# A change to a kernel

A Trainium2 kernel in raw Bass. Each change is traced through the code before it is run; then its result is given, and at the end why.

## The inputs

From the reference program:

~~~python
D_MODEL = 1024
BATCH = 1
SEQ = 512
DEPTH = 1
GRID_W = 64
CTX_LEN = 256
H_RET = 4
RET_DK = 128
RET_DV = 128
RET_W = H_RET * RET_DV
H_GDN = 4
GDN_DK = 128
GDN_DV = 128
GDN_W = H_GDN * GDN_DV
SHORT_CONV = 3
CHUNK = 128
ROPE_BASE = 10000.0
N_STATE = 2 * RET_W + 2 * GDN_W + 4 * H_GDN
N_QUERY = 2 * RET_W + 2 * GDN_W + 2 * D_MODEL
N_IN = N_STATE + N_QUERY
N_EXPERTS = 64
TOP_K = 8
N_GROUPS = 8
TOPK_GROUPS = 4
D_EXPERT = 256
D_SHARED = 256
ROUTED_SCALE = 2.5
EXPERT_BLOCK = 128
EPS = 1e-6
D_MIX = D_MODEL
CONV_CH = D_MIX // 2
CONV_WIDTH = 31
N_HEADS = 8
HEAD_DIM = (D_MIX - CONV_CH) // N_HEADS
ATTN_W = N_HEADS * HEAD_DIM
NA_ROWS = 8
NA_COLS = 16
QB_W = 16
KB_W = 32
N_EXPERTS_2 = 16
D_EXPERT_2 = 2048
EC_FACTOR = 2
N_MOD = 6
NEG_INF = -1e30
W_IN_COLS = 2 * CONV_CH + 3 * ATTN_W
_drawn_inputs = setup_inputs
def setup_inputs(seed=0):
    out = dict(first_inputs(seed))
    for name, value in second_inputs(seed + 1).items():
        if name != "x":
            out[name + "_2"] = value
    return out
def setup_inputs(seed=0):
    import zlib
    import numpy as np
    out = dict(_drawn_inputs(seed))
    spreads = {}
    factors = {'norm_mix_post': 3.65,
     'norm_ffn_post': 5.486,
     'ret_gn_w': 4.362,
     'gdn_norm_w': 4.1,
     'ctx_2': 3.268,
     'b_mod_2': 4.5,
     'norm_mix_g_2': 8.0,
     'conv_b_2': 8.0,
     'conv_ln_g_2': 8.0,
     'conv_ln_b_2': 8.0,
     'rpb_2': 8.0,
     'norm_ffn_g_2': 8.0}
    for name, (base, spread) in spreads.items():
        noise = np.random.default_rng([zlib.crc32(name.encode()), seed]).standard_normal(out[name].shape)
        drawn = base * np.exp(spread * noise) if base else spread * noise
        out[name] = jnp.asarray(drawn.astype(out[name].dtype))
    for name, factor in factors.items():
        out[name] = (out[name] * factor).astype(out[name].dtype)
    return out
~~~

## The kernel

This version passes the check below. Parts that the changes do not touch are left out, as marked.

~~~python
from contextlib import ExitStack
import concourse.bass as bass
import numpy as np
from concourse import mybir
ALU = mybir.AluOpType
ACT = mybir.ActivationFunctionType
F32 = mybir.dt.float32
I32 = mybir.dt.int32
U32 = mybir.dt.uint32
AX = mybir.AxisListType.X
EPS = 1e-6
NX, NC = 4, 2
# ... lines 13 to 50 left out
    cols, at = {}, 0
# ... lines 52 to 57 left out
class Signal:
    def __init__(self, sem, unit):
        self.sem, self.unit, self.n, self.table, self.total = sem, unit, 0, {}, None
    def up(self, *step):
        self.n += self.unit
        assert self.total is None or self.n <= self.table[step], (step, self.n)
        if self.total is None:
            self.table[step] = self.n
        return self.sem, self.unit
    def at(self, *step):
        return self.sem, self.table[step] if self.total is not None else 0
    def now(self):
        return self.sem, self.n
    def end(self):
        return self.sem, self.total
class Signals:
    def __init__(self, nc, ctx):
        self.nc, self.ctx, self.by = nc, ctx, {}
    def __call__(self, name, unit=1):
        if name not in self.by:
            self.by[name] = Signal(self.ctx.enter_context(self.nc.semaphore(name)), unit)
        return self.by[name]
    def dma(self, name):
        return self(name, 16)
# ... lines 82 to 89 left out
        self.arena, self.at, self.hi = arena, lo, hi
# ... lines 91 to 103 left out
class Kernel:
    W = 53100
    def __init__(self, nc, ctx, I, out):
        self.nc, self.I, self.out = nc, I, out
        self.S = Signals(nc, ctx)
        self.arena = ctx.enter_context(nc.sbuf_tensor("arena", [128, self.W], F32))
        self.ps = [ctx.enter_context(nc.psum_tensor(f"b{i}", [128, 512], F32)) for i in range(8)]
# ... lines 111 to 122 left out
        ar = self.area(self.base1)
        self.HT = ar(8 * 768).rearrange("p (k n) -> p k n", k=8)
        self.keep1 = ar.at
# ... lines 126 to 133 left out
        self.slotd = dram("slotd", [128, 130], I32)
    def area(self, lo, hi=None):
        return Area(self.arena, lo, hi or self.W)
# ... lines 137 to 140 left out
class Norm:
    def __init__(self, K, name, tiles, bufs, trash, ssc, dstT, banks):
        self.K, self.name, self.tiles, self.bufs, self.trash = K, name, tiles, bufs, trash
        self.ssc, self.dstT, self.banks = ssc, dstT, banks
        S = K.S
        self.mm, self.dve, self.act, self.pool = S("norm_mm"), S("norm_dve"), S("norm_act"), S("norm_pool")
# ... lines 147 to 154 left out
    def scale(self, e, i):
        n, nb, r = self.name, len(self.bufs), self.ssc[:, i:i + 1]
        src, A, _, _ = self.tiles[i]
# ... lines 158 to 167 left out
    def transpose(self, e, i):
        n, nb, N = self.name, len(self.bufs), len(self.banks)
        e.wait_ge(*self.pool.at(n, i))
        for half in range(2):
            before = 2 * i + half - N
            if before >= 0:
                e.wait_ge(*(self.dve if before % 2 else self.act).at(n, "out", before // 2))
            for q in range(4):
                x = e.transpose(self.bank(i, half)[:, hs(q)], self.bufs[i % nb][:, hs(half * 4 + q)], self.K.ident)
            x.then_inc(*self.mm.up(n, i, half))
# ... lines 178 to 206 left out
    def done(self, e):
        self.out(e, len(self.tiles) - 1)
class Rows:
    def __init__(self, K, name, rows, gains, banks):
        self.K, self.name, self.rows, self.gains, self.banks = K, name, rows, gains, banks
        S = K.S
        self.mm, self.dve, self.act = S("rows_mm"), S("rows_dve"), S("rows_act")
    def spread(self, e, n):
        N = len(self.banks)
        _, j, sel, _, _ = self.rows[n]
# ... lines 217 to 226 left out
        dst, _, _, gain, _ = self.rows[n]
# ... lines 228 to 232 left out
    def take_dve(self, e, n):
        dst, _, _, gain, plus = self.rows[n]
        if gain is not None:
            for h in range(2):
                cs = slice(h * 512, (h + 1) * 512)
                e.wait_ge(*self.mm.at(self.name, n, h))
                e.scalar_tensor_tensor(out=dst[:, cs], in0=self.K.ps[self.banks[(2 * n + h) % len(self.banks)]][:, :],
                                       scalar=plus, in1=self.gains[:, gain, cs],
                                       op0=ALU.add, op1=ALU.mult).then_inc(*self.dve.up(self.name, n, h))
    def done(self, e):
        for n, row in enumerate(self.rows):
            last = all((r[3] is None) != (row[3] is None) for r in self.rows[n + 1:])
            if last:
                e.wait_ge(*(self.act if row[3] is None else self.dve).at(self.name, n, 1))
def first_rows(K):
    S, C, I, ps, msb = K.S, K.C, K.I, K.ps, K.msb
    ar = K.area(K.keep1)
# ... lines 250 to 255 left out
    came_w = [S.dma(f"modw{k}") for k in range(8)]
    came_c, came_c2, came_b, came_const = S.dma("cvec"), S.dma("cvec2"), S.dma("modb"), S.dma("consts")
    came_gain, came_x, came_cx = S.dma("gains"), S.dma("x"), S.dma("cx")
    mm, dve, act_ = S("first_mm"), S("first_dve"), S("first_act")
    rows = Rows(K, "first", [(S1c, 0, "selc", None, 0.0), (A1c, 1, "selc", 0, 1.0),
                             (S1x, 0, "selx", None, 0.0), (A1x, 1, "selx", 0, 1.0)], gains, range(3, 8))
    hb = [ring[0][:, i * 1024:(i + 1) * 1024] for i in range(3)]
    norm = Norm(K, "mix1", [(K.X[:, i, :], A1x, S1x, i * 128) if i < 4 else (cx[:, i - 4, :], A1c, S1c, i * 128)
                            for i in range(6)], hb, ring[1][:, 0:1024], ss, K.HT, range(8))
    K.norm1 = norm
# ... lines 266 to 323 left out
def projections(K):
    S, C, I, ps, HT = K.S, K.C, K.I, K.ps, K.HT
    ar = K.area(K.keep1)
    K.FM = FM = ar(12 * 772).rearrange("p (b n) -> p b n", b=12)
    K.RK = RK = ar(3072).rearrange("p (t n) -> p t n", t=6)
    K.RV = RV = ar(3072).rearrange("p (t n) -> p t n", t=6)
    K.RQ = RQ = ar(2048).rearrange("p (t n) -> p t n", t=4)
    K.GAB = GAB = ar(96).rearrange("p (t n) -> p t n", t=6)
    K.keep2 = ar.at
    wab = ar(128).rearrange("p (k n) -> p k n", k=8)
    cw = ar(36).rearrange("p (b n) -> p b n", b=12)
    wr = [ar(4096).rearrange("p (k n) -> p k n", k=8) for _ in range(2)]
    cv = [ar(772), ar(772)]
    lgs = K.tiny(24)
    K.lg, K.alog, K.dtb = lgs[:, 0:8], lgs[:, 8:16], lgs[:, 16:24]
    came_w = [S.dma("win0"), S.dma("win1")]
    came_ab, came_cw, came_lg = S.dma("wab"), S.dma("convw"), S.dma("decays")
    mm, dve, act_, pool_ = S("proj_mm"), S("proj_dve"), S("proj_act"), S("proj_pool")
    K.proj_act, K.proj_dve, K.proj_pool, K.came_lg = act_, dve, pool_, came_lg
    SC = 128.0 ** -0.5
    groups = [("ab", 0, GAB[:, t, :], t, "A" if t % 2 == 0 else "V") for t in range(6)]
    for ci, (kind, b0) in enumerate((("g", 0), ("v", 4), ("q", 8)), 1):
# ... lines 346 to 348 left out
    for ci, (kind, M, tiles) in enumerate((("rk", RK, 6), ("rv", RV, 6), ("rq", RQ, 4)), 4):
        groups += [(kind, ci, M[:, t, :], t, "A") for t in range(tiles)]
    of = lambda ci: [i for i, g in enumerate(groups) if g[1] == ci]
    by = lambda i: act_ if groups[i][4] == "A" else dve
    chunk = {1: 2, 2: 3, 3: 5, 4: 0, 5: 1, 6: 4}
# ... lines 354 to 358 left out
        for ci in range(1, 7):
# ... lines 360 to 365 left out
        for i, (kind, ci, dst, where, _) in enumerate(groups):
# ... lines 367 to 380 left out
    def width(i):
        kind, where = groups[i][0], groups[i][3]
        return 16 if kind == "ab" else where[2] if kind in "gvq" else 512
    def take_act(e, i):
        e.wait_ge(*mm.at(i))
        e.activation(groups[i][2], ps[i % 8][:, 0:width(i)], ACT.Copy,
                     scale=SC if groups[i][0] == "rk" else 1.0).then_inc(*act_.up("out", i))
    def take_dve(e, i):
        e.wait_ge(*mm.at(i))
        e.tensor_copy(groups[i][2], ps[i % 8][:, 0:width(i)]).then_inc(*dve.up("out", i))
# ... lines 391 to 415 left out
            e.tensor_scalar(mid, src[:, 1:n - 1], cw[:, b, 1:2], None, ALU.mult).then_inc(*dve.up("tap", b, 0))
# ... lines 417 to 430 left out
    K.proj_last = {kind: of(ci)[-1] for ci, kind in ((4, "rk"), (5, "rv"), (6, "rq"))}
    K.rope_k = Rope(K, "k", RK)
    K.rope_q = Rope(K, "q", RQ)
# ... lines 434 to 436 left out
        C, S = K.C, K.S
# ... lines 438 to 450 left out
        e.tensor_tensor(self.t2, self.t2, u[0], ALU.add).then_inc(*v.up(n, "done"))
# ... lines 452 to 458 left out
        S, I = K.S, K.I
        self.K, self.mring = K, mring
# ... lines 461 to 466 left out
        self.mm, self.dve = S("modrow_mm"), S("modrow_dve")
# ... lines 468 to 477 left out
        _, bm, _, b, dst = self.blocks[j]
# ... lines 479 to 508 left out
def by_heads(K):
    S, FM, ps = K.S, K.FM, K.ps
    ar = K.area(K.keep2)
    ar(128), ar(36)
    K.KT = KT = ar(3072).rearrange("p (h n) -> p h n", h=4)
    K.QT = QT = ar(2048).rearrange("p (h n) -> p h n", h=4)
    K.KM = KM = ar(3072).rearrange("p (t n) -> p t n", t=6)
    K.VM = VM = ar(3072).rearrange("p (t n) -> p t n", t=6)
    K.keep3 = ar.at
# ... lines 518 to 520 left out
    SC = 128.0 ** -0.5
    mm, dve, act_, pool_ = S("heads_mm"), S("heads_dve"), S("heads_act"), S("heads_pool")
    K.heads_mm, K.heads_dve, K.heads_act, K.heads_pool = mm, dve, act_, pool_
    col = lambda t: 1 + 128 * t if t < 4 else 515 + 128 * (t - 4)
    groups = [("v", t) for t in range(6)] + [("k", t) for t in range(6)] + [("q", t) for t in range(4)]
# ... lines 526 to 528 left out
    by = lambda i: act_ if i % 2 == 0 else dve
# ... lines 530 to 533 left out
        for i, (kind, t) in enumerate(groups):
# ... lines 535 to 549 left out
        kind, t = groups[i]
        if kind in dst:
            return dst[kind][:, t, :], ps[i % 7][:, :]
        return dstT[kind][:, :, t * 128:(t + 1) * 128], heads(ps[i % 7][:, :])
    def act(e):
        e.wait_ge(*K.proj_dve.end())
        for i in range(len(groups)):
            if i == N_TM:
                for name, r in (("k", rk), ("q", rq)):
                    e.wait_ge(*dve.at("sum", name))
                    e.activation(r, r, ACT.Sqrt, bias=K.eps, scale=1.0).then_inc(*act_.up("sqrt", name))
            if i % 2 == 0:
                o, s = target(i)
                e.wait_ge(*mm.at(i))
                e.activation(o, s, ACT.Copy).then_inc(*act_.up("out", i))
# ... lines 565 to 576 left out
    def dve_(e):
        e.wait_ge(*K.proj_act.end())
# ... lines 579 to 587 left out
    def pool(e):
        e.wait_ge(*mm.at(N_TM - 1))
        e.wait_ge(*K.proj_act.end())
# ... lines 591 to 598 left out
        e.wait_ge(*K.rope_k.v.at("k", "done"))
# ... lines 600 to 603 left out
def all_of(e, *signals):
    for s in signals:
        e.wait_ge(*s.end())
def retention(K):
    S, C, ps = K.S, K.C, K.ps
# ... lines 609 to 617 left out
    ar = K.area(K.keep3)
    QS = [ar(512), ar(512)]
    K.keep4 = ar.at
    ra = K.area(K.R0, K.R0 + 4096)
    K.RO = RO = ra(2048).rearrange("p (t n) -> p t n", t=4)
    K.GO = ra(2048).rearrange("p (t n) -> p t n", t=4)
# ... lines 624 to 626 left out
    K.LA = LA = K.tiny(48).rearrange("p (t n) -> p t n", t=6)
    K.BE = BE = K.tiny(48).rearrange("p (t n) -> p t n", t=6)
# ... lines 629 to 631 left out
    mm, dve, act_, pool_ = S("ret_mm"), S("ret_dve"), S("ret_act"), S("ret_pool")
    K.ret = (mm, dve, act_, pool_)
    orders = ((4, 5, 0, 1, 2, 3), (5, 4, 3, 2, 1, 0))
    T = [("kt", t) for t in range(6)] + [("qt", t) for t in range(4)]
    groups = T + [("scan", s, d) for s in range(5) for d in range(2)]
# ... lines 637 to 650 left out
    def pe(e):
        all_of(e, K.heads_dve, K.heads_act)
        e.wait_ge(*K.rope_q.v.at("q", "done"))
# ... lines 654 to 682 left out
    def act(e):
        all_of(e, K.heads_mm, K.heads_dve, K.rope_q.v)
        e.wait_ge(*K.came_lg.at())
        for h in range(4):
            e.activation(DT[:, h, :], C["dist"], ACT.Exp, scale=lg[:, h:h + 1]).then_inc(*act_.up("dt", h))
            e.activation(tmpd[:, h, :], C["dist"], ACT.Exp, scale=lg[:, 4 + h:5 + h]).then_inc(*act_.up("tmpd", h))
        for h in range(8):
            e.activation(QD[:, h, :], C["row1" if h < 4 else "row128"], ACT.Exp, scale=lg[:, h:h + 1]).then_inc(*act_.up("qd", h))
        e.wait_ge(*dve.at("kd"))
        e.activation(KD, KD, ACT.Exp).then_inc(*act_.up("kd"))
        e.activation(CD, lg, ACT.Exp, scale=128.0).then_inc(*act_.up("cd"))
        for i, g in enumerate(T):
            if i % 2 == 0:
                e.wait_ge(*mm.at(*g))
                dst = (RKT if g[0] == "kt" else RQT)[:, :, g[1] * 128:g[1] * 128 + 128]
                e.activation(dst, heads(bank[g][:, :]), ACT.Copy).then_inc(*act_.up("out", g))
# ... lines 699 to 702 left out
        e.activation(w1, w1, ACT.Exp, scale=-1.0).then_inc(*act_.up("exp"))
        e.activation(alog, alog, ACT.Exp).then_inc(*act_.up("alog"))
        for t in range(4):
            e.wait_ge(*mm.at("o", t))
            e.activation(RO[:, t, :], bank["o", t][:, :], ACT.Copy).then_inc(*act_.up("o", t))
# ... lines 708 to 712 left out
        e.tensor_tensor(DT, DT, per_col(C["up"], 4), ALU.mult).then_inc(*dve.up("dt", 0))
# ... lines 714 to 782 left out
def delta_rule(K):
    S, C, ps = K.S, K.C, K.ps
# ... lines 785 to 793 left out
    rows = ModRows(K, mring, gw(512))
    mm, dve, act_, pool_ = S("gdn_mm"), S("gdn_dve"), S("gdn_act"), S("gdn_pool")
    K.gdn = (mm, dve, act_, pool_)
    K.modrows = rows
# ... lines 798 to 826 left out
    order = [(n, u) for tick in range(ticks) for n, ph in under_way(tick) for u in uses(n, ph)]
    bank = {x: ps[i % 7] for i, x in enumerate(order)}
    before = {x: order[i - 7] for i, x in enumerate(order) if i >= 7}
# ... lines 830 to 942 left out
    def act_phase(e, n, ph):
        s, d, t = units[n]
        B = sets[n % 3]
        if ph == 0:
# ... lines 947 to 952 left out
            e.activation(B["A"], B["A"], ACT.Exp, scale=-1.0).then_inc(*act_.up(n, "A"))
            e.activation(B["ET"], B["ET"], ACT.Exp).then_inc(*act_.up(n, "ET"))
            e.activation(B["neg"][:, 0:4], B["neg"][:, 0:4], ACT.Exp).then_inc(*act_.up(n, "tail"))
        elif ph == 2:
            e.wait_ge(*mm.at(n, "T"))
            e.activation(B["AT"], bank[n, "T"][:, :], ACT.Copy).then_inc(*act_.up(n, "T"))
        elif ph < 15 and ph % 2 and ph > 1:
            u = ("P", ph // 2)
            e.wait_ge(*mm.at(n, u))
            e.activation(B["A"], bank[n, u][:, :], ACT.Copy).then_inc(*act_.up(n, u))
        elif ph == 15:
            e.wait_ge(*mm.at(n, "W"))
            e.activation(B["wT"], bank[n, "W"][:, :], ACT.Copy, scale=-1.0).then_inc(*act_.up(n, "W"))
        elif ph == 17 and t < 4 and first[t] == n:
            e.wait_ge(*mm.at(n, "O"))
            e.activation(GO[:, t, :], bank[n, "O"][:, :], ACT.Copy).then_inc(*act_.up(n, "O"))
# ... lines 969 to 978 left out
        be = BE[:, t, d * 4:d * 4 + 4]
# ... lines 980 to 989 left out
                e.tensor_scalar(B["A"][:, hs(h)], p[:, hs(h)], B["g"][:, h:h + 1], 0.0, ALU.subtract, ALU.max).then_inc(*dve.up(n, "A", h))
# ... lines 991 to 996 left out
                e.scalar_tensor_tensor(out=B["A"][:, hs(h)], in0=bank[n, "K"][:, hs(h)], scalar=be[:, h:h + 1], in1=B["A"][:, hs(h)],
                                       op0=ALU.mult, op1=ALU.mult).then_inc(*dve.up(n, "K"))
# ... lines 999 to 1029 left out
                    e.tensor_copy(S_[d], p[:, :]).then_inc(*dve.up(n, "S"))
# ... lines 1031 to 1034 left out
                    e.tensor_tensor(S_[d], S_[d], p[:, :], ALU.add).then_inc(*dve.up(n, "S"))
# ... lines 1036 to 1079 left out
def mixer_out(K):
# ... lines 1081 to 1089 left out
    wr = [ar(4096) for _ in range(3)]
# ... lines 1091 to 1108 left out
    came_gnw, came_x, came_gain, came_rows = S.dma("gnw"), S.dma("xagain"), S.dma("gainsout"), S.dma("rows2")
    came_w = [S.dma(f"wout{i}") for i in range(3)]
# ... lines 1111 to 1141 left out
    def sp(e):
# ... lines 1143 to 1145 left out
        for n in range(10):
# ... lines 1147 to 1150 left out
            e.dma_start(wr[n % 3], chunks[n]).then_inc(*came_w[n % 3].up(n))
# ... lines 1152 to 1155 left out
        e.dma_start(wr[1], I["w_in_2"][3]).then_inc(*came_w[1].up("k"))
        e.wait_ge(*mm.at("mt", 3, 1))
        e.dma_start(gains, I["gains"]).then_inc(*came_gain.up("out"))
# ... lines 1159 to 1164 left out
        for t in range(4):
            if t == 3:
                e.wait_ge(*mm.at("wo", 3, 0))
                e.dma_start(wr[2], I["w_in_2"][4]).then_inc(*came_w[2].up("v"))
            e.wait_ge(*norm.pool.at("ffn1", t))
            e.dma_start(K.h2d[t * 128:(t + 1) * 128, :], norm.bufs[t]).then_inc(*kept.up(t))
    def pe(e):
        all_of(e, *K.gdn[1:])
        all_of(e, K.modrows.dve)
        for i, g in enumerate(groups):
# ... lines 1175 to 1177 left out
            if g[0] == "gate":
                _, n, t = g
                if t == 0:
                    e.wait_ge(*came_w[n % 3].at(n))
# ... lines 1182 to 1191 left out
            elif g[0] in ("ro", "go"):
                kind, t, c = g
                if (t, c) == (0, 0):
                    n = 6 if kind == "ro" else 7
                    e.wait_ge(*came_w[n % 3].at(n))
# ... lines 1197 to 1241 left out
    def wo(e, t):
        for c in range(2):
            e.wait_ge(*came_w[(8 + c) % 3].at(8 + c))
# ... lines 1245 to 1248 left out
    def context(e, kind, i):
        p = ps[(4, 5, 0, 1)[i] if kind == "k" else 2 + i]
        if i == 0:
            e.wait_ge(*came_w[1 if kind == "k" else 2].at(kind))
# ... lines 1253 to 1267 left out
    def act(e):
        all_of(e, *K.gdn)
        for n in range(6):
# ... lines 1271 to 1274 left out
            if n == 1:
                e.wait_ge(*dve.at("sums"))
                e.activation(r2, r2, ACT.Sqrt, bias=K.eps, scale=1.0 / 128).then_inc(*act_.up("sqrt", 2))
                e.activation(r3, r3, ACT.Sqrt, bias=K.eps, scale=1.0 / 128).then_inc(*act_.up("sqrt", 3))
        for kind, dst in (("ryt", RYT), ("gyt", GYT)):
            for t in (0, 2):
                e.wait_ge(*mm.at(kind, t))
                e.activation(dst[:, :, hs(t)], heads(bank[kind, t][:, :]), ACT.Copy).then_inc(*act_.up(kind, t))
        for t in range(4):
            e.wait_ge(*mm.at("mt", t, 0))
            e.activation(MT[:, 0:4, hs(t)], heads(bank["mt", t, 0][:, :]), ACT.Copy).then_inc(*act_.up("mt", t, 0))
# ... lines 1286 to 1290 left out
        for t in range(4):
            O = GT[:, t, 0:1024]
            for c in range(2):
                e.wait_ge(*mm.at("wo", t, c))
                e.activation(O[:, c * 512:(c + 1) * 512], ps[2 * t + c][:, :], ACT.Copy).then_inc(*act_.up("wo", t, c))
# ... lines 1296 to 1299 left out
            e.activation(ssm[:, t:t + 1], ssm[:, t:t + 1], ACT.Sqrt, bias=K.eps, scale=1.0 / 1024).then_inc(*act_.up("rms", t))
# ... lines 1301 to 1322 left out
    def take(e, kind, i):
        e.wait_ge(*mm.at(kind, i))
        if kind == "k":
            e.activation(KFc[:, i, :], ps[(4, 5, 0, 1)[i]][:, 0:256], ACT.Copy).then_inc(*act_.up(kind, i))
        else:
            e.activation(VTc[:, i, :], ps[2 + i][:, :], ACT.Copy).then_inc(*act_.up(kind, i))
    def dve_(e):
# ... lines 1330 to 1370 left out
        e.wait_ge(*came_gain.at("out"))
# ... lines 1372 to 1418 left out
BLOCKS = 64 + RANKS2
MORE = 56
def experts(K):
# ... lines 1422 to 1452 left out
    E0, GI, WS, xr = later(160), later(160), later(160), later(512)
# ... lines 1454 to 1471 left out
    blocks = [(w, b) for w, r in enumerate(ranks, 1) for b in ((r, 64 + r) if r < RANKS2 else (r,))]
    N = len(blocks)
    last_of = {w: i for i, (w, _) in enumerate(blocks)}
    def place_of(w):
        return w % 3 if w else 2
    def load(e, w):
        if w:
            ex = 0 if isinstance(e, Count) else e.value_load(ERK.bitcast(I32)[0:1, ranks[w - 1]:ranks[w - 1] + 1], min_val=0, max_val=63)
# ... lines 1480 to 1490 left out
    def sp(e):
        e.wait_ge(*K.mix[0].at("k", 3))
        K.rows_first2.done(e)
# ... lines 1494 to 1496 left out
        K.norm2.done(e)
# ... lines 1498 to 1503 left out
        e.dma_start(K.ovd[0:1, :], NOV.bitcast(I32)[0:1, :]).then_inc(*came_ov.up(0))
        e.dma_start(K.ovd[1:1 + MORE, :].rearrange("e o -> o (e)"), EXI.bitcast(I32)[0:1, :]).then_inc(*came_ov.up(1))
# ... lines 1506 to 1508 left out
    def pe(e):
        K.norm2.done(e)
# ... lines 1511 to 1625 left out
    def act(e):
        K.norm2.done(e)
# ... lines 1628 to 1642 left out
        e.activation(WS, ps[7][:, 0:160], ACT.Copy).then_inc(*act_.up("ws"))
        e.wait_ge(*act_.now())
        ov_act(e)
        for i in range(N + 1):
# ... lines 1647 to 1651 left out
            if i > 0:
# ... lines 1653 to 1656 left out
                if q == 0:
                    e.wait_ge(o["end"], 16)
                b = blocks[q][1]
                e.activation(Y[q % 4], ps[4 + q % 2][:, :], ACT.Copy, scale=WS[:, b:b + 1]).then_inc(*act_.up("y", q))
            if i < N:
                e.wait_ge(*mm.at("hidT", i))
                e.activation(HDT[i % 2], ps[2 + i % 2][:, 0:128], ACT.Copy).then_inc(*act_.up("hidT", i))
    def shared_act1(e, n):
# ... lines 1665 to 1671 left out
        e.activation(up, p[:, :, 1, :], ACT.Copy).then_inc(*act_.up("s_up", n))
    def shared_act2(e, n):
        e.wait_ge(*mm.at("s_hidT", n))
        e.activation(HST[n % 2], ps[2][:, 0:256], ACT.Copy).then_inc(*act_.up("s_hidT", n))
    def shared_act3(e, n):
        e.wait_ge(*mm.at("s_dn", n))
        e.wait_ge(*(began[n % 2].at(n - 2) if n >= 2 else zeroed.at()))
        for c in range(2):
            e.activation(SY[n % 2][:, c * 512:(c + 1) * 512], ps[3 + c][:, :], ACT.Copy).then_inc(*act_.up("s_y", n, c))
# ... lines 1681 to 1738 left out
    def place(e):
# ... lines 1740 to 1756 left out
        e.tensor_copy(POS.bitcast(I32), ps[6][:, 0:256].rearrange("p (t n) -> p t n", t=4)).then_inc(*dve.up("POSi"))
        e.wait_ge(*dve.now())
        e.tensor_scalar(Qi.bitcast(I32), POS.bitcast(I32), 6, None, ALU.logical_shift_right).then_inc(*dve.up("Qi"))
        e.wait_ge(*dve.now())
        e.tensor_copy(QF, Qi.bitcast(I32)).then_inc(*dve.up("QF"))
        e.tensor_copy(POS, ps[6][:, 0:256].rearrange("p (t n) -> p t n", t=4)).then_inc(*dve.up("POSd"))
        e.wait_ge(*mm.at("ranks"))
        e.tensor_copy(ERK.bitcast(I32)[0:1, 0:64], ps[5][0:1, 64:128]).then_inc(*dve.up("erk"))
# ... lines 1765 to 1768 left out
        e.scalar_tensor_tensor(out=D, in0=ps[7][:, 128:192], scalar=float(BLOCKS), in1=CAPB, op0=ALU.add, op1=ALU.subtract).then_inc(*dve.up("D", 0))
        e.tensor_scalar(NOV.bitcast(I32), ps[7][:, 192:193], 1.0, None, ALU.max).then_inc(*dve.up("nov"))
# ... lines 1771 to 1788 left out
        e.tensor_copy(SLi.bitcast(I32), SLf).then_inc(*dve.up("slot", 2))
        e.wait_ge(*dve.now())
        e.tensor_scalar(Pi.bitcast(I32), SLi.bitcast(I32), 8, None, ALU.logical_shift_right).then_inc(*dve.up("Pi"))
        e.tensor_scalar(Bi.bitcast(I32), SLi.bitcast(I32), 255, None, ALU.bitwise_and).then_inc(*dve.up("Bi"))
        e.wait_ge(*dve.now())
        e.tensor_copy(Pf, Pi.bitcast(I32)).then_inc(*dve.up("Pf"))
        e.tensor_copy(Bf, Bi.bitcast(I32)).then_inc(*dve.up("Bf"))
        e.wait_ge(*dve.now())
        e.wait_ge(*mm.at("whose"))
        e.tensor_scalar(EXI.bitcast(I32)[0:1, :], ps[5][0:1, 128:128 + MORE], 63.0, None, ALU.min).then_inc(*dve.up("exi"))
# ... lines 1799 to 1809 left out
        e.scalar_tensor_tensor(out=GI.bitcast(I32), in0=ps[6][:, 0:160], scalar=C["below"], in1=E0, op0=ALU.add, op1=ALU.add).then_inc(*dve.up("slots"))
    def dve_(e):
        K.norm2.done(e)
# ... lines 1813 to 1816 left out
        place(e)
# ... lines 1818 to 1831 left out
    def gather(e, i):
        if i < N:
# ... lines 1834 to 1836 left out
            e.indirect_dma_start(XG[i % 4], None, K.h2d2, off(GI.bitcast(U32)[:, b:b + 1]), bounds_check=1023,
                                 oob_is_err=False).then_inc(*came_xg[i % 4].up(i))
    def pool(e):
        K.norm2.done(e)
# ... lines 1841 to 1854 left out
        for i in range(N):
# ... lines 1856 to 1860 left out
            e.indirect_dma_start(K.yd[i % 2], off(GI.bitcast(U32)[:, b:b + 1]), Y[i % 4], None, bounds_check=1023,
                                 oob_is_err=False, compute_op=ALU.add).then_inc(*yout[i % 4].up(i))
    o = {n: S("o_" + n).sem for n in ("idx", "w", "xg", "xt", "xc", "gu", "si", "hm", "ht", "hc", "dn", "yc", "yw", "free", "end")}
    came_ov = S.dma("ovn")
    pdump = K.tiny(1)
    gcol, wcol = K.tiny(1), K.tiny(1)
    xtr, hd, hdt, yb = XGT[0], HD[0], HDT[0], Y[0]
    def more(e):
        all_of(e, came_ov)
        return e.value_load(K.ovd[0:1, 0:1], min_val=1, max_val=MORE)
    def ov_sp(e):
        if isinstance(e, Count):
            load(e, 2)
            return
        n = more(e)
# ... lines 1876 to 1886 stand in the diff
            e.wait_ge(o["free"], i * 16 + 16)
            e.dma_start(GUB[0], I["w_gu"][bass.ds(ex, 1)][0]).then_inc(o["w"], 16)
            e.dma_start(DNB[0], I["w_dn"][bass.ds(ex, 1)][0]).then_inc(o["w"], 16)
            e.wait_ge(o["free"], i * 16 + 32)
            e.dma_start(gcol.bitcast(I32), K.slotd[:, bass.ds(i + 2, 1)], allow_slow_non_contiguous=True).then_inc(o["idx"], 16)
            e.dma_start(wcol.bitcast(I32), K.slotd[:, bass.ds(i + 66, 1)], allow_slow_non_contiguous=True).then_inc(o["idx"], 16)
        e.dma_start(K.ovd[64:65, :], K.ovd[0:1, :]).then_inc(o["end"], 16)
        e.wait_ge(o["end"], 48)
    def ov_pool(e):
        if isinstance(e, Count):
            return
        with e.Fori(0, more(e)) as i:
            e.wait_ge(o["idx"], i * 32 + 32)
            e.tensor_tensor(pdump, C["below"], C["below"], ALU.add)
            e.drain()
            e.indirect_dma_start(xr, None, K.h2d2, off(gcol.bitcast(U32)), bounds_check=1023, oob_is_err=False).then_inc(o["xg"], 16)
# ... lines 1903 to 1905 left out
            e.indirect_dma_start(K.yd[0], off(gcol.bitcast(U32)), yb, None, bounds_check=1023, oob_is_err=False,
# ... lines 1907 to 1932 left out
    def ov_dve(e):
        if isinstance(e, Count):
            return
        with e.Fori(0, more(e)) as i:
# ... lines 1937 to 1943 left out
            e.tensor_scalar(yb, ps[4][:, :], wcol, None, ALU.mult).then_inc(o["yc"], 1)
# ... lines 1945 to 1949 left out
            e.activation(hd, ps[0][:, 0:128], ACT.Silu).then_inc(o["si"], 1)
    K.moe = (mm, dve, act_, pool_, *yout)
    return pe, dve_, act, pool, sp
def combine(K):
    S, ps, X = K.S, K.ps, K.X
    at = K.area(K.keep1 + 8192)
    YA, YB = [at(1024) for _ in range(4)], [at(1024) for _ in range(4)]
    trash, trash2 = at(1024), at(1024)
    tile = [K.yd[i].rearrange("(t p h) d -> t p (h d)", t=4, h=2) for i in range(2)]
    ss2 = K.ss2
# ... lines 1960 to 1966 stand in the diff
            for i, Y in ((0, YA), (1, YB)):
                e.dma_start(Y[t], tile[i][t]).then_inc(*came_y[2 * t + i].up("y", t))
    def begin(e):
        e.wait_ge(*came_y[0].at("y", 0))
    def pe(e):
        begin(e)
    def act(e):
        begin(e)
        for t in range(4):
            r = ss2[:, 16 + t:17 + t]
# ... lines 1977 to 1980 left out
            e.activation(r, r, ACT.Sqrt, bias=K.eps, scale=1.0 / 1024).then_inc(*act_.up("rms", t))
            if t:
                square(e, t - 1)
            if t > 1:
                norm_x.out_act(e, t - 2)
        square(e, 3)
        norm_x.out_act(e, 2)
        norm_x.out_act(e, 3)
    def square(e, t):
        e.wait_ge(*dve.at("x", t))
        norm_x.square(e, t)
# ... lines 1992 to 2003 left out
    def dve_(e):
        begin(e)
        for t in range(4):
            total(e, t)
            if t:
                norm_x.scale(e, t - 1)
            residual(e, t)
            if t > 1:
                norm_x.out_dve(e, t - 2)
        norm_x.scale(e, 3)
        norm_x.out_dve(e, 2)
        norm_x.out_dve(e, 3)
    def pool(e):
        begin(e)
        norm_x.shifts(e)
    return pe, dve_, act, pool, sp
def projections2(K):
    S, I, ps, HT = K.S, K.I, K.ps, K.HT
    ar = K.area(K.keep1 + 2048)
    fm = lambda n: ar(4 * n).rearrange("p (b n) -> p b n", b=4)
    K.QF, K.KF = QF, KF = fm(512), fm(512)
    K.VT = VT = ar(2048).rearrange("p (t n) -> p t n", t=4)
    K.VC, K.CY, K.YCT, K.YAT = VC, CY, YCT, YAT = fm(542), fm(512), fm(512), fm(512)
    K.RPB = [ar(896).rearrange("p (m n) -> p m n", m=14) for _ in range(2)]
    cw = fm(32)
# ... lines 2029 to 2074 stand in the diff
                else:
                    x = e.matmul(p[:, :], w[:, k, hs(where)], HT[:, k, 0:512], start=(k == 0), stop=(k == 7))
            x.then_inc(*mm.up(i))
    def act(e):
        norm.done(e)
        for i, (kind, _, where) in enumerate(groups):
            p = ps[i % 8]
            if kind == "vc":
                continue
            if kind == "q" and where == 0:
                for n in range(3):
                    rows.take_act(e, n)
            e.wait_ge(*mm.at(i))
            if kind == "sg":
                e.activation(VC[:, where, 15:527], p[:, :], ACT.Sigmoid).then_inc(*act_.up("out", i))
            elif kind == "q":
                e.activation(QF[:, where, :], p[:, :], ACT.Copy, scale=0.125).then_inc(*act_.up("out", i))
            elif kind == "k":
                e.activation(KF[:, where, :], p[:, :], ACT.Copy).then_inc(*act_.up("out", i))
            else:
# ... lines 2095 to 2111 stand in the diff
                e.scalar_tensor_tensor(out=CY[:, b, :], in0=VC[:, b, k:k + 512], scalar=cw[:, b, k:k + 1], in1=CY[:, b, :],
                                       op0=ALU.mult, op1=ALU.add).then_inc(*dve.up("tap", b, k))
    def pool(e):
# ... lines 2115 to 2120 stand in the diff
    QF, KF, VT, CY, YAT, KFc, VTc = K.QF, K.KF, K.VT, K.CY, K.YAT, K.KFc, K.VTc
    at_ = K.area(K.keep5)
    SB = [at_(1536).rearrange("p (h n) -> p h n", h=2) for _ in range(2)]
    HTf = K.HT.rearrange("p k n -> p (k n)")
    PT = [x.rearrange("p (k n) -> p k n", k=6) for x in (at_(3072), at_(3072), HTf[:, 0:3072], HTf[:, 3072:6144])]
    YCTf = K.YCT.rearrange("p b n -> p (b n)")
    RPB = K.RPB + [YCTf[:, i * 896:(i + 1) * 896].rearrange("p (m n) -> p m n", m=14) for i in range(2)]
    mx, mx2 = K.tiny(64), K.tiny(64)
    m4, v4 = K.tiny(4), K.tiny(4)
    wo_area = K.area(K.keep5 + 3072)
    K.wo = wo = [wo_area(4096).rearrange("p (k n) -> p k n", k=8) for _ in range(2)]
    K.YM = YM = K.VC.rearrange("p b n -> p (b n)")[:, 0:2048].rearrange("p (t n) -> p t n", t=4)
    CY4 = CY.rearrange("p b n -> p (b n)").rearrange("p (t n) -> p t n", t=4)
    came_r = [S.dma(f"rpb{i}") for i in range(4)]
    K.came_wo = came_wo = [S.dma("wo2_0"), S.dma("wo2_1")]
# ... lines 2136 to 2139 left out
    def sp(e):
        all_of(e, *K.proj2)
        for c in range(5):
            if c == 4:
# ... lines 2144 to 2146 left out
                continue
# ... lines 2148 to 2177 left out
    def pe(e):
        all_of(e, *K.proj2)
        for n in range(20):
# ... lines 2181 to 2186 left out
            if n == 0:
                for t in range(4):
                    if t >= 2:
                        e.wait_ge(*act_.at("ym", t - 2))
                    for b in range(4):
                        x = e.transpose(ps[6 + t % 2][:, hs(b)], CY[:, b, hs(t)], K.ident)
# ... lines 2193 to 2227 left out
    def pt(e, n, part, sig):
# ... lines 2229 to 2232 left out
        for i, k, m in PARTS[part]:
# ... lines 2234 to 2239 left out
            else:
                e.activation(d, s, ACT.Copy).then_inc(*act_.up("pt", n, part))
    def act(e):
        all_of(e, *K.proj2)
        for n in range(20):
            if n < 16:
# ... lines 2246 to 2248 left out
                e.activation(SB[n % 2][:, :, 512:768], ps[2][:, :].rearrange("p (h n) -> p h n", h=2), ACT.Copy).then_inc(*act_.up("ctx", n))
# ... lines 2250 to 2258 left out
            if n >= 5 and n % 4 == 3:
                c = (n - 5) // 4
                e.wait_ge(*mm.at("values", c, 5))
                e.activation(YAT[:, c, :], ps[6 + c % 2][:, :], ACT.Copy).then_inc(*act_.up("ya", c))
            if n == 0:
                for t in range(4):
                    e.wait_ge(*mm.at("ym", t))
                    e.activation(YM[:, t, :], ps[6 + t % 2][:, :], ACT.Copy).then_inc(*act_.up("ym", t))
            if n == 5:
                e.wait_ge(*dve.at("var"))
                e.activation(v4, v4, ACT.Sqrt, bias=K.eps, scale=1.0 / 512).then_inc(*act_.up("std"))
# ... lines 2270 to 2316 left out
def mixer_out2(K):
    S, ps, X = K.S, K.ps, K.X
    YAT, YCT, YM, wo = K.YAT, K.YCT, K.YM, K.wo
    lsc = K.CY.rearrange("p b n -> p (b n)")
# ... lines 2321 to 2326 left out
    def pe(e):
        all_of(e, *K.att)
        for i, g in enumerate(groups):
# ... lines 2330 to 2347 left out
    def act(e):
        all_of(e, *K.att)
        for t in (0, 2):
            e.wait_ge(*mm.at("yct", t))
            e.activation(YCT[:, :, hs(t)], heads(ps[t][:, :]), ACT.Copy).then_inc(*act_.up("yct", t))
    def dve_(e):
# ... lines 2354 to 2357 left out
        K.rows_b2.done(e)
        for i, g in enumerate(groups[4:], 4):
# ... lines 2360 to 2368 left out
def experts2(K):
    S, C, I, ps, X = K.S, K.C, K.I, K.ps, K.X
    early = K.area(K.base1)
    slots = [early(2048) for _ in range(7)]
    ar = K.area(early.at)
# ... lines 2374 to 2395 left out
    came_wr, came_gf, kept = S.dma("wrt2"), S.dma("late2"), S.dma("h2rows2")
    came = [S.dma(f"ring{i}") for i in range(NR)]
    came_xg = [S.dma("xs0"), S.dma("xs1")]
    sent = S.dma("out")
# ... lines 2400 to 2407 left out
    at = {u: i for i, u in enumerate(pieces)}
    source = {"g": I["w_gate_2"], "u": I["w_up_2"], "d": I["w_down_2"]}
    def opened(e):
        all_of(e, *K.mix2)
        K.rows_b2.done(e)
    def sp(e):
        all_of(e, *K.att)
        for i, (kind, n, q) in enumerate(pieces):
# ... lines 2416 to 2424 left out
            if i == 9:
                e.wait_ge(*kept.at(3))
                norm.done(e)
# ... lines 2428 to 2435 left out
        for s in S.by.values():
            if s.total:
                e.wait_ge(*s.end())
# ... lines 2439 to 2442 left out
    def pe(e):
        opened(e)
        norm.transposes(e)
        norm.done(e)
# ... lines 2447 to 2536 left out
    def act(e):
        opened(e)
        norm.run_act(e, lambda e, i: None)
        for t in range(4):
            e.wait_ge(*mm.at("route", t))
            e.activation(EXf[:, t, :], ps[t][:, 0:16], ACT.Copy).then_inc(*act_.up("logit", t))
# ... lines 2543 to 2554 left out
        for t in range(4):
# ... lines 2556 to 2559 left out
            e.activation(r, r, ACT.Sqrt, bias=K.eps, scale=1.0 / 1024).then_inc(*act_.up("rms", t))
    def tokens_act(e, q):
# ... lines 2562 to 2564 left out
        e.activation(XS[q % 2][:, 0:4, :], heads(ps[6][:, :]), ACT.Copy).then_inc(*act_.up("tokens", q))
# ... lines 2566 to 2570 left out
    def dve_(e):
# ... lines 2572 to 2595 left out
        e.tensor_copy(IDP.bitcast(I32), ps[6][:, 32:40]).then_inc(*dve.up("pairs"))
        e.tensor_copy(ID16, ps[6][:, 0:16]).then_inc(*dve.up("id16"))
        e.tensor_copy(W16, ps[6][:, 16:32]).then_inc(*dve.up("columns"))
        e.wait_ge(*came_gf.end())
# ... lines 2600 to 2635 left out
    def final(e, t):
# ... lines 2637 to 2640 left out
        e.wait_ge(*came_gf.end())
# ... lines 2642 to 2688 left out
def layouts(i):
    f = lambda k: np.asarray(i[k])
    A = {"consts": CONSTS}
# ... lines 2692 to 2708 left out
    cw = f("gdn_conv")[0]
# ... lines 2710 to 2738 left out
    cw = np.concatenate([f("conv_w_2")[0], f("conv_b_2")[0][None]])
# ... lines 2740 to 2763 left out
~~~

## The check

Each version is built for the chip and then run in the instruction-level simulator with its race detector on. The run must end, and the outputs must be finite and agree with the reference within bounds. A version can fail by a data race, a semaphore race, a deadlock, NaN or inf, wrong values, a read of memory that it has not written, or a refusal by the build. The simulator fills memory that was never written with NaN and refuses most reads of bytes that still belong to an earlier tile. The race detector takes semaphore waits and drains, with what follows from them, as order. Queue order serves between TensorE's matmuls and transposes, except in the row-tile case below; on another engine it does not order a compute instruction's write after an earlier compute instruction's read, whatever the distance. It also counts as data races, when nothing orders them, two engines on one PSUM bank and 32-partition quadrant, reads included; two matmuls from different row tiles of one tiling mode into one bank and quadrant; and two Pool instructions in which different Q7 cores both read or both write the same 16 partitions, the cores being counted from each operand's start partition. A wait on an engine's compute instruction covers its earlier compute instructions. Most reads of SBUF or PSUM bytes last written under another tensor's name are refused, padding included.

## Change 1, to the kernel above

~~~diff
--- before.py
+++ after.py
@@ -1876,11 +1876,11 @@
         e.dma_start(K.ovd[64:65, :], K.ovd[0:1, :]).then_inc(o["free"], 16)
         load(e, 2)
         e.wait_ge(*dve.at("slots"))
-        e.dma_start(gcol.bitcast(I32), GI.bitcast(I32)[:, 96:97], allow_slow_non_contiguous=True).then_inc(o["idx"], 16)
-        e.dma_start(K.slotd[:, 1:65], GI.bitcast(I32)[:, 96:160]).then_inc(o["end"], 16)
+        e.dma_start(gcol.bitcast(I32), GI.bitcast(I32)[:, BLOCKS:BLOCKS + 1], allow_slow_non_contiguous=True).then_inc(o["idx"], 16)
+        e.dma_start(K.slotd[:, 1:65], GI.bitcast(I32)[:, BLOCKS:BLOCKS + 64]).then_inc(o["end"], 16)
         e.wait_ge(*act_.at("ws"))
-        e.dma_start(wcol.bitcast(I32), WS.bitcast(I32)[:, 96:97], allow_slow_non_contiguous=True).then_inc(o["idx"], 16)
-        e.dma_start(K.slotd[:, 65:129], WS.bitcast(I32)[:, 96:160]).then_inc(o["end"], 16)
+        e.dma_start(wcol.bitcast(I32), WS.bitcast(I32)[:, BLOCKS:BLOCKS + 1], allow_slow_non_contiguous=True).then_inc(o["idx"], 16)
+        e.dma_start(K.slotd[:, 65:129], WS.bitcast(I32)[:, BLOCKS:BLOCKS + 64]).then_inc(o["end"], 16)
         e.wait_ge(o["end"], 32)
         with e.Fori(0, n) as i:
             ex = e.value_load(K.ovd[bass.ds(i + 1, 1), 0:1], min_val=0, max_val=63)
@@ -1960,7 +1960,7 @@
     came_y = [S.dma(f"ring{i}") for i in range(8)]
     dve, act_ = S("comb_dve"), S("comb_act")
     norm_x = Norm(K, "mix2x", [(X[:, t, :], K.A1x, K.S1x, t * 128) for t in range(4)], YA, trash2, ss2[:, 0:4], K.HT, range(4, 8))
-    K.norm3 = norm_x
+    K.norm3, K.comb = norm_x, dve
     def sp(e):
         all_of(e, *K.moe)
         for t in range(4):
@@ -2029,46 +2029,52 @@
     K.lnr = lnr = ar(1024)
     gain = ar(1024)
     K.keep5 = ar.at
-    wr = [ar(4096) for _ in range(2)]
+    wr = [ar(4096), ar(4096), K.area(K.keep1 + 12504)(4096)]
     came_cw, K.came_ln, came_gain = S.dma("convw2"), S.dma("lnr"), S.dma("gains2")
-    came_w = [S.dma("win2_0"), S.dma("win2_1")]
+    came_w = [S.dma("win2_0"), S.dma("win2_1"), S.dma("win2_2")]
     mm, dve, act_, pool_ = S("proj2_mm"), S("proj2_dve"), S("proj2_act"), S("proj2_pool")
     K.proj2 = (mm, dve, act_, pool_)
     norm = K.norm3
     K.rows_b2 = rows = Rows(K, "block2b", [(K.G1, 2, "selx", None, 0.0), (K.S2, 3, "selx", None, 0.0), (K.G2, 5, "selx", None, 0.0),
                                            (K.A2, 4, "selx", 0, 1.0)], gain.rearrange("p (n d) -> p n d", n=1), range(4, 8))
-    groups = [("v", 0, t) for t in range(4)] + [("sg", 1, f) for f in range(4)] + [("vc", 2, f) for f in range(4)]
-    groups += [("q", 3, f) for f in range(4)] + [("k", 4, f) for f in range(4)]
-    chunk = (4, 1, 0, 2, 3)
-    of = lambda ci: [i for i, g in enumerate(groups) if g[1] == ci]
+    of = {"v": 0, "sg": 1, "vc": 2, "q": 3, "k": 4}
+    order = [("v", 0), ("v", 1), *(("sg", f) for f in range(4)), *(("vc", f) for f in range(4)), ("v", 2), ("v", 3),
+             *(("q", f) for f in range(4)), *(("k", f) for f in range(4))]
+    groups = [(kind, of[kind], where) for kind, where in order]
+    chunk, place = (4, 1, 0, 2, 3), (0, 1, 2, 1, 0)
+    number = {g: i for i, g in enumerate(order)}
     by = lambda i: dve if groups[i][0] == "vc" else act_
     def sp(e):
         for ci in range(5):
-            if ci >= 2:
-                e.wait_ge(*mm.at(of(ci - 2)[-1]))
-            e.dma_start(wr[ci % 2], I["w_in_2"][chunk[ci]]).then_inc(*came_w[ci % 2].up(ci))
-            if ci == 1:
+            if ci == 2:
                 norm.done(e)
+                e.wait_ge(*K.comb.at("x", 3))
+            if ci >= 3:
+                e.wait_ge(*mm.at(number["sg" if ci == 3 else "v", 3]))
+            e.dma_start(wr[place[ci]], I["w_in_2"][chunk[ci]]).then_inc(*came_w[place[ci]].up(ci))
+            if ci == 2:
                 e.dma_start(cw, I["convw_2"]).then_inc(*came_cw.up())
                 e.dma_start(lnr, I["lnr_2"]).then_inc(*K.came_ln.up())
                 e.dma_start(gain, I["gains_2"][:, 1, :]).then_inc(*came_gain.up("second"))
     def pe(e):
         for i, (kind, ci, where) in enumerate(groups):
-            if kind == "v":
+            if kind == "v" and where < 2:
                 norm.transpose(e, where)
-            if kind == "q" and where == 0:
+            if i == 2:
+                norm.transpose(e, 2)
+                norm.transpose(e, 3)
+                norm.done(e)
+            if (kind, where) == ("q", 0):
                 for n in range(4):
-                    if n == 0:
-                        e.wait_ge(*act_.at("out", of(1)[-1]))
                     rows.spread(e, n)
-                rows.done(e)
-            if i == of(ci)[0]:
-                e.wait_ge(*came_w[ci % 2].at(ci))
+            e.wait_ge(*came_w[place[ci]].at(ci))
             if kind == "v":
                 norm.out(e, where)
-            if 8 <= i < 12 or i >= 16:
+            if i >= 8:
                 e.wait_ge(*by(i - 8).at("out", i - 8))
-            p, w = ps[i % 8], wr[ci % 2].rearrange("p (k n) -> p k n", k=8)
+            if 12 <= i < 16:
+                rows.done(e)
+            p, w = ps[i % 8], wr[place[ci]].rearrange("p (k n) -> p k n", k=8)
             for k in range(8):
                 if kind == "v":
                     x = e.matmul(p[:, :], HT[:, k, hs(where)], w[:, k, :], start=(k == 0), stop=(k == 7))
@@ -2095,17 +2101,18 @@
                 e.activation(VT[:, where, :], p[:, :], ACT.Copy).then_inc(*act_.up("out", i))
     def dve_(e):
         norm.done(e)
-        for i in of(2):
-            f = groups[i][2]
+        for f in range(4):
+            i = number["vc", f]
             e.wait_ge(*mm.at(i))
-            e.wait_ge(*act_.at("out", of(1)[f]))
+            e.wait_ge(*act_.at("out", number["sg", f]))
             e.tensor_tensor(VC[:, f, 15:527], VC[:, f, 15:527], ps[i % 8][:, :], ALU.mult).then_inc(*dve.up("out", i))
-        e.wait_ge(*came_gain.at("second"))
-        rows.take_dve(e, 3)
         e.wait_ge(*dve.now())
         e.wait_ge(*pool_.at("pad", 1))
         e.wait_ge(*came_cw.at())
-        for b in range(4):
+        for b in range(3):
+            if b == 1:
+                e.wait_ge(*came_gain.at("second"))
+                rows.take_dve(e, 3)
             e.tensor_scalar(CY[:, b, :], VC[:, b, 0:512], cw[:, b, 0:1], cw[:, b, 31:32], ALU.mult, ALU.add).then_inc(*dve.up("tap", b, 0))
             for k in range(1, 31):
                 e.wait_ge(*dve.now())
@@ -2115,6 +2122,14 @@
         norm.done(e)
         e.memset(VC[:, :, 0:15], 0.0).then_inc(*pool_.up("pad", 0))
         e.memset(VC[:, :, 527:542], 0.0).then_inc(*pool_.up("pad", 1))
+        e.wait_ge(*pool_.now())
+        e.wait_ge(*came_cw.at())
+        e.wait_ge(*dve.at("out", number["vc", 3]))
+        e.tensor_scalar(CY[:, 3, :], VC[:, 3, 0:512], cw[:, 3, 0:1], cw[:, 3, 31:32], ALU.mult, ALU.add).then_inc(*pool_.up("tap", 0))
+        for k in range(1, 31):
+            e.wait_ge(*pool_.now())
+            e.scalar_tensor_tensor(out=CY[:, 3, :], in0=VC[:, 3, k:k + 512], scalar=cw[:, 3, k:k + 1], in1=CY[:, 3, :],
+                                   op0=ALU.mult, op1=ALU.add).then_inc(*pool_.up("tap", k))
     return pe, dve_, act, pool, sp
 def attention(K):
     S, C, I, ps = K.S, K.C, K.I, K.ps
~~~

### Trace

1. Hunks in order.
- `ov_sp`: the columns `96:97` and `96:160` of `GI` and `WS` become `BLOCKS:BLOCKS + 1` and `BLOCKS:BLOCKS + 64`.
- `combine`: `K.comb` now names the `comb_dve` signal.
- `projections2` setup: a third `wr` buffer at `K.keep1 + 12504`, a new semaphore `win2_2`, a new group order, and `chunk`, `place`, `number`.
- `sp`: new waits, and loads by `place`.
- `pe`: transposes 2 and 3 move to `i == 2`, the wait before `rows.spread` goes, the bank-reuse wait becomes `i >= 8`, and `rows.done` moves.
- `dve_`: taps for b 0 to 2 only, with `take_dve` at b = 1.
- `pool`: taps for b = 3.

2. Does `BLOCKS` equal 96? `RANKS2` is not printed. `GI` and `WS` are `later(160)`, and the overflow columns of the passing code are 96 to 159, which is 64 columns. `BLOCKS` is also the constant in the slot arithmetic `scalar=float(BLOCKS)`. `BLOCKS + 64 = 160` fits the width exactly when `RANKS2` is 32. The spelling changes and the bytes do not.

3. Where does `wr[2]` lie? Offsets are relative to `keep1`, with `ar` starting at 2048:
- `QF` 2048, `KF` 4096, `VT` 6144, `VC` 8192 to 10360, `CY` to 12408.
- `YCT` to 14456, `YAT` to 16504, `RPB[0]` 16504 to 17400.

The new buffer is 12504 to 16600, inside `YCT`, `YAT` and 96 columns of `RPB[0]`. It misses `VC` and `CY`, which are live now. The printed work on `YCT`, `YAT` and `RPB` belongs to attention and later, behind `all_of(e, *K.proj2)`. From `combine` it covers most of `YB` (12288 to 16384) and the head of `trash` (16384 to 17408). The load at ci = 2 waits `norm.done(e)` and `K.comb.at("x", 3)`. The label ("x", 3) exists, since `square` waits on `dve.at("x", t)`. The body of `total` and the ACT rms lines are left out, but by their names they precede residual 3. Nothing printed contradicts the reuse.

4. SP loads by hand. ci 0 goes to place 0 (v), ci 1 to place 1 (sg), ci 2 to place 2 (vc). ci 3 goes to place 1 after `mm.at(5)`, which is sg 3. ci 4 goes to place 0 after `mm.at(11)`, which is v 3. The expression `"sg" if ci == 3 else "v", 3` parses as a two-part key. `came_w[0]` reaches 16 then 32, and the wait for 16 at i = 11 precedes the ci 4 load, so increments of two loads never mix. The `cw`, `lnr` and `gain` loads still follow `norm.done`.

5. The PE order and banks (`i % 8`) are:
- v0 in 0, v1 in 1, sg0 to sg3 in 2 to 5, vc0 to vc3 in 6, 7, 0, 1.
- v2 in 2, v3 in 3, q0 to q3 in 4 to 7, k0 to k3 in 0 to 3.

The norm transposes use banks 4 to 7. Tiles 2 and 3 run at i = 2 and are followed by `norm.done(e)`, so sg2 in bank 4 comes after the evacuations, and `HT[:, k, 0:512]` is complete for sg0. Can that hang? Pool shifts have four buffers, and ACT and DVE reach outputs 2 and 3 with no need of a projection matmul. There is no cycle.

6. Is every reused bank waited for? At i = 8 PE waits out 0, at 9 out 1, at 10 out 2, at 11 out 3. These protect banks 0 to 3. At i = 12 the code reaches `if (kind, where) == ("q", 0)` first and runs `rows.spread(e, n)` for n 0 to 3. Only afterwards does it run `e.wait_ge(*by(i - 8).at("out", i - 8))` for out 4.

7. Which banks does `spread` write? `take_dve` reads `self.banks[(2 * n + h) % len(self.banks)]` with `range(4, 8)`, so row 0 is in 4 and 5 and row 1 in 6 and 7. The previous users are sg2 and sg3 (i = 4, 5), read by ACT's Sigmoid, and vc0 and vc1 (i = 6, 7), read by DVE's `tensor_tensor`. The old order had sg in banks 4 to 7, covered by `act_.at("out", of(1)[-1])`. That wait is removed.

8. Could another wait cover them? PE's newest knowledge of ACT is out 3, and a later ACT instruction is not covered by it. PE has waited for no DVE `out` of this phase at all. `came_w[0].at(0)` comes from a DMA issued long before. SP's ci 3 load waits only on `mm`. Part of the body of `Rows.spread` is left out, but `Rows` holds `rows_mm`, `rows_dve` and `rows_act`, not `proj2_act` or `proj2_dve`, and row 0 has no earlier row. So the spread matmul into bank 4 is unordered with the ACT read of sg2. Bank 5 is the same with sg3, and banks 6 and 7 with DVE's reads. The Trainium skill's PSUM page says that a TensorE write beside another engine's access to one bank and quadrant must be guarded by a semaphore, since nothing arbitrates.

9. Would it also deadlock? `rows.done` at i = 12 needs ACT rows 0 to 2 and DVE row 3. ACT takes its rows after v3, and DVE takes row 3 after the 31 taps of b = 0. Those taps need vc outputs, pads and `cw`, none of which is behind q. It makes progress.

10. The Pool taps: `VC`, `CY` and `cw` are all SBUF, so the no-PSUM rule holds. The first tap waits for both pads, for `came_cw`, and for DVE's vc3 output. Each following tap waits `pool_.now()`. DVE writes only `CY` rows 0 to 2 and Pool only row 3. Attention waits all of `K.proj2`, which includes `pool_`.

11. Weighing: layout, load order and Pool work show no fault in the printed lines. The row spreads into banks 4 to 7 have lost their order after the ACT and DVE reads. This missing order is independent of timing and comes before any visible value error. The forecast is a data race on PSUM, first between the row 0 spread in bank 4 and ACT's read of sg2.

Verdict before the run: it fails with a data race (chance of passing: 6 in 100).

### Result

The version was refused by the build.

~~~text
ValueError: I-17452: Engine Pool is invalid for TensorScalarPtr instruction. Must be DVE. A scalar_tensor_tensor runs only on the Vector engine (DVE), and the compiler refuses the program. Use nc.vector.scalar_tensor_tensor
  line 2776, in kernel: build(nc, aps, out)
  line 2696, in build: @block.gpsimd
  line 2699, in _: stage[3](e)
  line 2131, in pool: e.scalar_tensor_tensor(out=CY[:, 3, :], in0=VC[:, 3, k:k + 512], scalar=cw[:, 3, k:k + 1], in1=CY[:, 3, :],
~~~

## Trying a fix

The message names line 2131 in `pool`: `e.scalar_tensor_tensor(out=CY[:, 3, :], ...)` is a TensorScalarPtr instruction issued from Pool, and that form runs only on DVE. Moving the b = 3 taps from `dve_` to `pool` set it off; trace step 10 checked memory and waits, not the instruction. Each Pool tap needs a `tensor_scalar` product and a `tensor_tensor` sum, with a wait between them and 512 scratch columns. `wr[2]` serves: only ci 2 uses it, and DVE's vc3 output, awaited by Pool, follows its last matmul. Trace step 8 also holds: at i = 12 `rows.spread` writes banks 4 to 7 with no wait for ACT's sg2 and sg3 or DVE's vc0 and vc1. PE must wait for sg3 and vc1 there.

~~~diff
--- before.py
+++ after.py
@@ -2066,4 +2066,6 @@
                 norm.done(e)
             if (kind, where) == ("q", 0):
+                e.wait_ge(*act_.at("out", number["sg", 3]))
+                e.wait_ge(*dve.at("out", number["vc", 1]))
                 for n in range(4):
                     rows.spread(e, n)
@@ -2129,6 +2131,7 @@
         for k in range(1, 31):
             e.wait_ge(*pool_.now())
-            e.scalar_tensor_tensor(out=CY[:, 3, :], in0=VC[:, 3, k:k + 512], scalar=cw[:, 3, k:k + 1], in1=CY[:, 3, :],
-                                   op0=ALU.mult, op1=ALU.add).then_inc(*pool_.up("tap", k))
+            e.tensor_scalar(wr[2][:, 0:512], VC[:, 3, k:k + 512], cw[:, 3, k:k + 1], None, ALU.mult).then_inc(*pool_.up("mul", k))
+            e.wait_ge(*pool_.now())
+            e.tensor_tensor(CY[:, 3, :], CY[:, 3, :], wr[2][:, 0:512], ALU.add).then_inc(*pool_.up("tap", k))
     return pe, dve_, act, pool, sp
 def attention(K):
~~~

Pool keeps the b = 3 convolution with two instructions per tap, each waited for, and the first `tensor_scalar` on Pool already passed the point of refusal. The scratch adds no space and lies in `YCT`, which attention touches only after Pool's end. The two PE waits depend on nothing behind q. The risks are a later refusal of pointer scalars on Pool and overlaps set by left-out lines, chiefly around `wr[2]`. Chance of passing: 77 in 100.

The patched version passed the check.

The passing check confirms that Pool accepts `tensor_scalar` with a pointer scalar and `tensor_tensor` for these taps. The patch removes the refused instruction and keeps the b = 3 taps on Pool; the version was not run on a chip. "Each Pool tap needs" both instructions holds for taps 1 to 30 only: tap 0 stays one `tensor_scalar`. No run tested the two PE waits alone, so the race that they close is not proven.

## Why change 1 failed

The deciding rule comes from the build's message: `scalar_tensor_tensor` is an instruction of the Vector engine alone, whatever memory its operands lie in and whatever waits surround it. Before the change all four channel blocks ran their taps in `dve_`, where it is legal.

For the second suspicion the rule is that a TensorE write into a PSUM bank and quadrant must be ordered against every read or write of another engine there. Before the change `act_.at("out", of(1)[-1])` stood in front of `rows.spread` and covered the readers of banks 4 to 7.

On a chip. The build refuses this version, so no program exists and nothing reaches a chip.

The trace in hindsight. Step 10 went wrong. It closed the Pool taps with "all SBUF, so the no-PSUM rule holds" and the waits, and took for granted that Pool has the instruction. The added line `e.scalar_tensor_tensor` sits in `def pool(e)`, while every printed earlier use whose engine is visible is in Vector code. The call should have been asked about by name.

Steps 6 to 8 describe a second fault, masked by the refusal, and no run showed it. The patched version has its order: at i = 12 PE waits for sg3 on ACT and vc1 on DVE, which also cover sg2 and vc0, before `rows.spread`. Its pass agrees with the suspicion but does not prove what the detector would have said.

Step 11 repeated the error of step 10 when it said that the Pool work shows no fault in the printed lines. It put the race first, although a refusal by the build comes before any simulation.

To carry over. When a change moves a loop from the Vector engine to Pool, check each instruction by name for legality on Pool, apart from where its operands lie; `scalar_tensor_tensor` is refused there. When it reorders the users of PSUM banks, recheck the waits, removed and kept, against each bank's new last use by another engine, read or write.
